# A change to a kernel

A Trainium2 kernel in Tile. Each change is traced through the code before it is run; then its result is given, and at the end why.

## The inputs

From the reference program:

~~~python
D_MODEL = 1024
BATCH = 1
SEQ = 1024
DEPTH = 2
DEC_BATCH = 1
DEC_SEQ = 1024
PAST_LEN = 128
GRID_W = 64
HEAD_DIM = 64
N_MIXERS = 4
GROUP_W = D_MODEL // N_MIXERS
N_HEADS_G = GROUP_W // HEAD_DIM
N_KV = 2
REP = N_HEADS_G // N_KV
KV_W = N_KV * HEAD_DIM
D_MIX = N_MIXERS * GROUP_W
RWKV_DECAY_RANK = 64
RWKV_A_RANK = 64
RWKV_SHIFT_W = 3 * GROUP_W + RWKV_DECAY_RANK + RWKV_A_RANK
LRU_C = 8.0
LRU_BLOCKS = 4
LRU_BLK = GROUP_W // LRU_BLOCKS
CONV_W = 4
CONV_LEFT = 2
Q_BLOCK = 128
WINDOW = 128
ROPE_THETA = 10000.0
NORM_EPS = 1e-6
GN_EPS = 64e-5
NEG = -1e30
A_W = RWKV_SHIFT_W + GROUP_W
B_W = GROUP_W + 2 * KV_W + GROUP_W
C_W = 2 * GROUP_W
D_W = GROUP_W + 2 * KV_W + GROUP_W
D_IN = A_W + B_W + C_W + D_W
kernel_name = "hybrid_bidir_parallel_heads_encoder"
_drawn_inputs = setup_inputs
def setup_inputs(seed: int = 0) -> dict:
    key = jax.random.key(seed)
    ks = jax.random.split(key, 24)
    L, G = DEPTH, GROUP_W
    nrm = lambda k, s: jax.random.normal(k, s, jnp.float32)
    a_target = jax.random.uniform(ks[20], (L, 2, G), jnp.float32, 0.9, 0.999)
    a_base = a_target ** (1.0 / LRU_C)
    lam = jnp.log(a_base) - jnp.log1p(-a_base)
    return {
        "x_prompt": nrm(ks[0], (BATCH, SEQ, D_MODEL)),
        "x_sample": nrm(ks[1], (DEC_BATCH, DEC_SEQ, D_MODEL)),
        "norm_g": 1.0 + 0.02 * nrm(ks[2], (L, D_MODEL)),
        "w_in": nrm(ks[3], (L, D_MODEL, D_IN)) * D_MODEL ** -0.5,
        "w_out": nrm(ks[4], (L, D_MIX, D_MODEL)) * D_MIX ** -0.5,
        "rwkv_shift": jax.random.uniform(ks[5], (L, 2, RWKV_SHIFT_W), jnp.float32, 0.0, 0.5),
        "rwkv_w0": jax.random.uniform(ks[6], (L, 2, G), jnp.float32, -6.0, 1.0),
        "rwkv_w_up": 0.1 * nrm(ks[7], (L, 2, RWKV_DECAY_RANK, G)),
        "rwkv_a0": 0.5 * nrm(ks[8], (L, 2, G)),
        "rwkv_a_up": 0.5 * RWKV_A_RANK ** -0.5 * nrm(ks[9], (L, 2, RWKV_A_RANK, G)),
        "rwkv_k_k": 0.85 + 0.02 * nrm(ks[10], (L, G)),
        "rwkv_k_a": 1.0 + 0.02 * nrm(ks[11], (L, G)),
        "rwkv_r_k": 0.1 * nrm(ks[12], (L, N_HEADS_G, HEAD_DIM)),
        "rwkv_ln_g": 1.0 + 0.02 * nrm(ks[13], (L, G)),
        "rwkv_ln_b": 0.02 * nrm(ks[14], (L, G)),
        "attn_q_norm": 1.0 + 0.02 * nrm(ks[15], (L, HEAD_DIM)),
        "attn_k_norm": 1.0 + 0.02 * nrm(ks[16], (L, HEAD_DIM)),
        "lru_conv_w": CONV_W ** -0.5 * nrm(ks[17], (L, CONV_W, G)),
        "lru_conv_b": 0.02 * nrm(ks[18], (L, G)),
        "lru_gate_w": LRU_BLK ** -0.5 * nrm(ks[19], (L, 2, 2, LRU_BLOCKS, LRU_BLK, LRU_BLK)),
        "lru_gate_b": 0.02 * nrm(ks[21], (L, 2, 2, G)),
        "lru_lambda": lam,
        "swa_sink": nrm(ks[22], (L, N_HEADS_G)),
        "final_g": 1.0 + 0.02 * nrm(ks[23], (D_MODEL,)),
    }
def setup_inputs(seed=0):
    import zlib
    import numpy as np
    out = dict(_drawn_inputs(seed))
    spreads = {}
    factors = {'rwkv_w_up': 3.346,
     'rwkv_k_k': 6.481,
     'rwkv_k_a': 5.482,
     'rwkv_ln_g': 7.083,
     'rwkv_ln_b': 6.307,
     'attn_q_norm': 8.0,
     'attn_k_norm': 8.0,
     'lru_gate_b': 26.206,
     'swa_sink': 6.403,
     'final_g': 8.435}
    for name, (base, spread) in spreads.items():
        noise = np.random.default_rng([zlib.crc32(name.encode()), seed]).standard_normal(out[name].shape)
        drawn = base * np.exp(spread * noise) if base else spread * noise
        out[name] = __import__('jax').numpy.asarray(drawn.astype(out[name].dtype))
    for name, factor in factors.items():
        out[name] = (out[name] * factor).astype(out[name].dtype)
    return out
~~~

## The kernel

This version passes the check below. Parts that the changes do not touch are left out, as marked.

~~~python
import math
from contextlib import ExitStack
import concourse.bass as bass
import concourse.tile as tile
from concourse import mybir
from concourse._compat import with_exitstack
F32 = mybir.dt.float32
F32R = mybir.dt.float32r
I32 = mybir.dt.int32
AF = mybir.ActivationFunctionType
ALU = mybir.AluOpType
AX = mybir.AxisListType
PSUM = bass.MemoryType.PSUM
DRAM = bass.MemoryType.DRAM
T = 1024
D = 1024
DEPTH = 2
ND = D // 128
NT = T // 128
CH = 64
NCH = T // CH
HT = T // 2
HC = NCH // 2
A_OFF, B_OFF, C_OFF, D_OFF = 0, 1152, 1920, 2432
ZA, ZB, ZD, ZC, ZN = 0, 7, 11, 15, 17
SC = -0.5 * math.exp(-0.5)
KEXP = 0.5 * CH * math.exp(-0.5)
LN2 = math.log(2.0)
# ... lines 29 to 35 stand in the diff
        pool = lambda name, bufs, **kw: ctx.enter_context(tc.tile_pool(name=name, bufs=bufs, **kw))
        self.const = pool("const", 1)
        self.par = pool("par", 2)
        self.smp = pool("small", 2)
        self.wp = pool("w", 2)
        self.pjp = pool("pj", 2, space=PSUM)
        self.pxp = pool("px", 3, space=PSUM)
        self.pap = pool("pa", 2, space=PSUM)
        self.psp = pool("ps", 1, space=PSUM)
        self.drp = pool("dr", 1, space=DRAM)
        self.n = 0
    def nm(self, s):
        self.n += 1
        return f"{s}_{self.n}"
    def t(self, pool, tag, shape=(128, HT), dt=F32, **kw):
        if tag in BUFS:
            kw["bufs"] = BUFS[tag]
        return pool.tile(list(shape), dt, tag=tag, name=self.nm(tag), **kw)
    def small(self, s, shape, dt=F32):
        return self.t(self.smp, s, shape, dt)
    def px(self, shape=(128, 512)):
        return self.t(self.pxp, "px", shape)
    def pa(self, shape=(128, 512)):
        return self.t(self.pap, "pa", shape)
    def pss(self, shape=(128, 512)):
        return self.t(self.psp, "ps", shape)
    def pj(self, shape=(128, 512)):
        return self.t(self.pjp, "pj", shape)
    def load(self, out, src):
        self.nc.sync.dma_start(out=out, in_=src)
    def mm(self, out, lhsT, rhs, start=True, stop=True, skip=False):
        if skip:
            self.nc.tensor.matmul(out=out, lhsT=lhsT, rhs=rhs, start=start, stop=stop, skip_group_check=True)
        else:
            self.nc.tensor.matmul(out=out, lhsT=lhsT, rhs=rhs, start=start, stop=stop)
    def load_consts(self):
# ... lines 72 to 84 stand in the diff
        self.load(self.bones, w["c_bones"])
        self.ones = c.tile([128, 64], F32, name="ones")
        nc.vector.memset(self.ones, 1.0)
        self.onesr = c.tile([128, 128], F32R, name="onesr")
        nc.vector.tensor_copy(out=self.onesr, in_=self.ones[:, 0:1].to_broadcast([128, 128]))
        self.gmask = c.tile([128, 2, 2, CH], F32, name="gmask")
        self.load(self.gmask, w["c_gmask"])
        self.rst = [c.tile([128, NT], F32, name=f"rst{s}") for s in range(2)]
        self.smask = c.tile([128, HT], F32, name="smask")
        nc.vector.memset(self.smask, 1.0)
        nc.vector.memset(self.smask.rearrange("p (c t) -> p c t", t=CH)[:, :, 0:1], 0.0)
        self.cb = c.tile([128, 4], F32, name="cb")
        nc.vector.memset(self.cb[:, 0:1], KEXP)
        nc.vector.memset(self.cb[:, 1:2], -KEXP - LN2)
        nc.vector.memset(self.cb[:, 2:3], 0.0)
    def load_layer(self, l):
        nc, w = self.nc, self.w
        L = {"l": l}
        rows = self.t(self.par, "rows", (R_ALL, 128))
        def put(r, src):
            self.load(rows[r:r + src.shape[0], :], src)
        v1 = lambda a: a.rearrange("(k p) -> k p", p=128)
        v2 = lambda a: a.rearrange("s (k p) -> (s k) p", p=128)
        put(R_NORM, v1(w["norm_g"][l]))
        put(R_SH0, v1(w["rwkv_shift"][l, 0]))
        put(R_SH1, v1(w["rwkv_shift"][l, 1]))
        put(R_W0, v2(w["rwkv_w0"][l]))
# ... lines 112 to 121 left out
        pt = self.px((128, R_ALL))
        nc.tensor.transpose(out=pt, in_=rows, identity=self.ident[:R_ALL, :R_ALL])
        par = self.t(self.par, "par", (128, R_ALL))
        nc.vector.tensor_copy(out=par, in_=pt)
# ... lines 126 to 136 left out
        v.tensor_scalar(out=x[:, X_HGB:X_HGB + 8], in0=par[:, R_GB:R_GB + 8], scalar1=0.5, scalar2=None, op0=ALU.mult)
        sp = self.t(self.par, "sp", (128, 6, 4))
        lam = par[:, R_LAM:R_LAM + 4]
# ... lines 140 to 142 left out
        nc.scalar.activation(out=sp[:, 2], in_=sp[:, 1], func=AF.Exp)
        v.tensor_scalar(out=sp[:, 3], in0=sp[:, 2], scalar1=2.0, scalar2=None, op0=ALU.add)
        v.reciprocal(out=sp[:, 3], in_=sp[:, 3])
# ... lines 146 to 148 left out
        for k in range(15, 0, -2):
            v.tensor_tensor(out=sp[:, 5], in0=sp[:, 5], in1=sp[:, 4], op=ALU.mult)
            v.tensor_scalar(out=sp[:, 5], in0=sp[:, 5], scalar1=2.0 / k, scalar2=None, op0=ALU.add)
        v.tensor_tensor(out=sp[:, 5], in0=sp[:, 5], in1=sp[:, 3], op=ALU.mult)
        v.tensor_tensor(out=sp[:, 5], in0=sp[:, 5], in1=sp[:, 0], op=ALU.add)
        v.tensor_scalar(out=x[:, X_LA:X_LA + 4], in0=sp[:, 5], scalar1=-4.0, scalar2=None, op0=ALU.mult)
        v.tensor_scalar(out=x[:, X_NLA:X_NLA + 4], in0=sp[:, 5], scalar1=4.0, scalar2=None, op0=ALU.mult)
# ... lines 156 to 162 stand in the diff
        L["sink"] = sk
        return L
    def rsqrt(self, x, shape, tag):
        v = self.nc.vector
        y = self.small(tag + "y", shape)
        t = self.small(tag + "t", shape)
        v.tensor_scalar(out=t.bitcast(I32), in0=x.bitcast(I32), scalar1=1, scalar2=None, op0=ALU.logical_shift_right)
        v.tensor_scalar(out=y.bitcast(I32), in0=t.bitcast(I32), scalar1=-1, scalar2=0x5F3759DF, op0=ALU.mult,
                        op1=ALU.add)
        for _ in range(3):
            v.scalar_tensor_tensor(out=t, in0=y, scalar=-0.5, in1=y, op0=ALU.mult, op1=ALU.mult)
            v.tensor_tensor(out=t, in0=t, in1=x, op=ALU.mult)
            v.scalar_tensor_tensor(out=y, in0=t, scalar=1.5, in1=y, op0=ALU.add, op1=ALU.mult)
        return y
    def rms_stat(self, acc, st):
        nc = self.nc
        pst = self.px((128, NT))
        for i in range(NT):
            self.mm(pst[:, i:i + 1], acc[:, 128 * i:128 * i + 128], self.ones[:, 0:1])
# ... lines 182 to 185 left out
    def add_sq(self, pool, acc, x, first):
# ... lines 187 to 189 left out
        else:
            sq = self.t(pool, "sq")
# ... lines 192 to 194 left out
        self.nc.scalar.copy(out=hi, in_=src)
        self.nc.vector.tensor_tensor(out=lo, in0=src, in1=hi.bitcast(F32), op=ALU.subtract)
    def load_x_first(self, x, xdram, st):
        nc = self.nc
        with self.tc.tile_pool(name=self.nm("xf"), bufs=2) as pool:
            acc = self.t(pool, "acc", (128, T), bufs=1)
            for half in range(2):
                s = slice(HT * half, HT * half + HT)
                xs = []
                for j in range(4):
                    xi = self.t(pool, "xin", (128, D), bufs=8)
                    i = 4 * half + j
                    self.load(xi, x[0, 128 * i:128 * i + 128, :])
                    xs.append(xi)
                for d in range(ND):
                    p = self.px()
                    for j in range(4):
                        nc.tensor.transpose(out=p[:, 128 * j:128 * j + 128], in_=xs[j][:, 128 * d:128 * d + 128],
                                            identity=self.ident)
                    xt = self.t(pool, "xt", bufs=4)
                    nc.vector.tensor_copy(out=xt, in_=p)
                    self.load(xdram[d, :, s], xt)
                    self.add_sq(pool, acc[:, s], xt, d == 0)
            self.rms_stat(acc, st)
    def norm(self, pool, xdram, st, L):
        nc = self.nc
        rb = []
        for half in range(2):
            pb = self.pj()
# ... lines 224 to 230 stand in the diff
        for d in range(ND):
            hi, lo = [self.t(pool, "h", (128, T), F32R) for _ in range(2)]
            for half in range(2):
                s = slice(HT * half, HT * half + HT)
                xt = self.t(pool, "m2")
                self.load(xt, xdram[d, :, s])
                nc.vector.scalar_tensor_tensor(out=xt, in0=xt, scalar=L["par"][:, R_NORM + d:R_NORM + d + 1],
                                               in1=rb[half], op0=ALU.mult, op1=ALU.mult)
                self.split(xt, hi[:, s], lo[:, s])
            h.append((hi, lo))
        return h
    def proj(self, wsrc, c0, h, cb):
        nc = self.nc
        ps = [self.pj() for _ in range(2)]
        for q in range(2):
            raw = self.t(self.wp, "wr", (128, 4, 128))
            nc.scalar.dma_start(out=raw, in_=wsrc[512 * q:512 * q + 512, c0:c0 + 128].rearrange("(k p) c -> p k c", p=128))
            hi = self.t(self.wp, "wh", (128, 4, 128), F32R)
            lo = self.t(self.wp, "wl", (128, 4, 128), F32R)
            nc.scalar.copy(out=hi, in_=raw)
            nc.gpsimd.tensor_tensor(out=lo, in0=raw, in1=hi.bitcast(F32), op=ALU.subtract)
            for half in range(2):
                s = slice(HT * half, HT * half + HT)
                for j in range(4):
                    hh, hl = h[4 * q + j]
# ... lines 256 to 258 left out
        for half in range(2):
# ... lines 260 to 273 left out
    def a_load(self, pool, zd, blk, hf, L, tag):
        nc = self.nc
        par, x = L["par"], L["x"]
# ... lines 277 to 293 left out
        self.nc.scalar.copy(out=dst, in_=p)
    def a_stage(self, pool, zd, bd, p, hf, L, S):
        nc, par, x = self.nc, L["par"], L["x"]
# ... lines 297 to 305 left out
        sq = self.t(pool, "tp")
        nc.scalar.activation(out=sq, in_=kk, func=AF.Square)
        pst = self.pa((128, 4, 2))
        for i in range(4):
            self.mm(pst[:, i, :], sq[:, 128 * i:128 * i + 128], self.bones)
        ss = self.small("kss", (128, 4, 2))
        nc.vector.tensor_scalar(out=ss, in0=pst, scalar1=1e-24, scalar2=None, op0=ALU.max)
        rs = self.rsqrt(ss, (128, 4, 2), "kn")
        ex = sq.rearrange("p (n h j) -> p n h j", h=2, j=64)
        nc.scalar.copy(out=ex, in_=rs.unsqueeze(3).to_broadcast([128, 4, 2, 64]))
        pb = self.pa()
# ... lines 317 to 321 left out
        P = {"vt": vt, "k": k, "r": r, "kk": kk}
        ksum = None
        for d in range(2):
            kd = self.a_prep_dir(pool, p, d, k, r, wa, kk, L, P)
# ... lines 326 to 330 left out
        pb = self.pa()
# ... lines 332 to 336 left out
    def a_prep_dir(self, pool, p, d, k, r, wa, kk, L, P):
        nc, par, x = self.nc, L["par"], L["x"]
# ... lines 339 to 342 left out
        tp = lambda: self.t(pool, "tp")
        th, tau = tp(), tp()
        for (b0, dst, bias) in ((0, th, X_HW0), (64, tau, X_HA0)):
# ... lines 346 to 349 left out
        cs, ep = tp(), tp()
# ... lines 351 to 358 left out
        kd = tau
# ... lines 360 to 362 left out
        ar = self.t(pool, "ar", (128, HC, 3, CH))
# ... lines 364 to 405 left out
    def a_inverse(self, pool, P):
# ... lines 407 to 412 left out
        sq = lambda t, o: t.rearrange("p n t -> p (n t)")[:, o:o + 256].rearrange("p (s t) -> p s t", t=16)
        n0, m, t, tc = sq(P["bk", 0], 0), sq(P["bk", 0], 256), sq(P["bk", 1], 0), sq(P["bk", 1], 256)
        src = nd.rearrange("d n (h p) t -> (d n h) p t", h=2)
        for b in range(4):
            self.load(n0[b::4], src[:, 16 * b:16 * b + 16, 16 * b:16 * b + 16])
        nc.scalar.copy(out=m[0:64], in_=n0[0:64])
# ... lines 419 to 439 left out
        px = self.pa((128, 2, HC, 16))
# ... lines 441 to 447 left out
        po = self.pa((128, 2, HC, 16))
# ... lines 449 to 452 left out
        t0, t1 = tcm[:, 0, :, 0:16], pcm[:, 1, :, 16:32]
# ... lines 454 to 458 left out
        px = self.pa((128, HC, 32))
# ... lines 460 to 465 left out
        po = self.pa((128, HC, 32))
# ... lines 467 to 470 left out
        for b0, b1 in B:
# ... lines 472 to 476 left out
    def a_post(self, pool, P, hf, S):
        nc = self.nc
        H = [slice(0, 64), slice(64, 128)]
        for d in range(2):
            nl, ar = P["nl", d], P["ar", d]
            S["am", d, hf] = ar
            xs = P["bk", d].rearrange("p n t -> p (n t)")
            for g in range(2):
                xq = xs[:, 512 * g:512 * g + 512].rearrange("p (n x t) -> p n x t", x=2, t=CH)
                na, kt = P["na", d, g], P["kt", d, g]
# ... lines 487 to 510 left out
        py = self.pa((128, HC, CH))
# ... lines 512 to 517 left out
        nc.scalar.copy(out=y, in_=py)
        S["y", hf] = y
    def a_steps(self, S):
# ... lines 521 to 524 left out
        for i in range(1, NCH - 1):
# ... lines 526 to 530 left out
            nc.vector.tensor_tensor(out=z(i), in0=z(i), in1=zp, op=ALU.add)
        for hf in range(2):
            py = self.pss((128, HC, CH))
            first = True
            for j in range(HC):
                c = HC * hf + j
                for d, i in ((0, c - 1), (1, NCH - 2 - c)):
                    if i >= 0:
                        for hs in H:
                            self.mm(py[hs, j], am(d, c)[hs, 1], z(i)[hs, d], start=first, stop=True, skip=True)
                        first = False
            y = S["y", hf]
            nc.vector.tensor_tensor(out=y, in0=y, in1=py, op=ALU.add)
    def a_out(self, pool, S, p, L, bd, od):
        nc, par = self.nc, L["par"]
        b3 = lambda t: t.unsqueeze(2).to_broadcast([128, HC, CH])
        for hf in range(2):
            y = S["y", hf]
            mu = self.small("mu", (128, HC))
# ... lines 550 to 556 stand in the diff
            nc.vector.tensor_scalar(out=va, in0=va, scalar1=1.0 / CH, scalar2=64e-5, op0=ALU.mult, op1=ALU.add)
            rs = self.rsqrt(va, (128, HC), "gn")
            nc.vector.tensor_tensor(out=y, in0=y, in1=b3(rs), op=ALU.mult)
            pt = self.pss((128, HC, CH))
            for j in range(HC):
                for hs in (slice(0, 64), slice(64, 128)):
                    self.mm(pt[hs, j], y[hs, j], self.ident[hs, hs])
            o = sq.rearrange("p c t -> p (c t)")
            nc.scalar.activation(out=o, in_=pt.rearrange("p c t -> p (c t)"), func=AF.Identity,
                                 scale=par[:, R_LNG + p:R_LNG + p + 1], bias=par[:, R_LNB + p:R_LNB + p + 1])
            yf = y.rearrange("p c t -> p (c t)")
            self.load(yf, bd[hf])
            nc.gpsimd.tensor_tensor(out=o, in0=o, in1=yf, op=ALU.add)
            self.load(od[:, HT * hf:HT * hf + HT], o)
    def mixer_a(self, zd, L, od):
        with self.tc.tile_pool(name=self.nm("a"), bufs=1) as pool:
# ... lines 573 to 575 left out
            L = dict(L, up=up)
            for p in range(2):
                S = {"z": [self.t(pool, f"z{q}", (128, 4, 2, CH)) for q in range(4)]}
# ... lines 579 to 583 left out
    def mixer_c(self, zd, L, od):
        nc, par, x = self.nc, L["par"], L["x"]
        col = lambda t, i: t[:, i:i + 1]
        with self.tc.tile_pool(name=self.nm("c"), bufs=1) as pool:
# ... lines 588 to 593 left out
            for p in range(2):
# ... lines 595 to 606 left out
                hs = []
                for d in range(2):
# ... lines 609 to 618 left out
                    nc.scalar.activation(out=a, in_=tg[0], func=AF.Exp, scale=la, bias=la)
                    nc.scalar.activation(out=tg[0], in_=tg[0], func=AF.Tanh, scale=nla, bias=nla)
                    a2 = big("a2", 2)
                    nc.scalar.activation(out=a2, in_=a, func=AF.Square)
                    nc.vector.scalar_tensor_tensor(out=a2, in0=a2, scalar=1.0, in1=tg[0], op0=ALU.add, op1=ALU.mult)
                    nc.scalar.activation(out=a2, in_=a2, func=AF.Sqrt, scale=0.25)
                    nc.vector.scalar_tensor_tensor(out=tg[1], in0=tg[1], scalar=1.0, in1=xc, op0=ALU.add,
# ... lines 626 to 628 left out
                    hd = big("hd", 2)
                    nc.vector.tensor_tensor_scan(out=rv(hd), data0=rv(a), data1=rv(tg[1]), initial=0.0, op0=ALU.mult,
                                                 op1=ALU.add)
                    hs.append(hd)
# ... lines 633 to 875 stand in the diff
            oh = []
            for d in range(ND):
                hi, lo = [self.t(pool, "oh", (128, T), F32R) for _ in range(2)]
                for half in range(2):
                    s = slice(HT * half, HT * half + HT)
                    t, g = self.t(pool, "m2"), self.t(pool, "m2")
                    self.load(t, od[d][:, s])
                    self.load(g, gd[d][:, s])
                    nc.vector.scalar_tensor_tensor(out=t, in0=t, scalar=0.5, in1=g, op0=ALU.mult, op1=ALU.mult)
                    self.split(t, hi[:, s], lo[:, s])
                oh.append((hi, lo))
            acc = self.t(pool, "acc", (128, T), bufs=1)
            for b in range(ND):
                def cb(half, p, b=b):
                    s = slice(HT * half, HT * half + HT)
                    xo = self.t(pool, "m2")
                    self.load(xo, xdram[b, :, s])
                    nc.vector.tensor_tensor(out=xo, in0=xo, in1=p, op=ALU.add)
# ... lines 894 to 901 left out
    def final(self, xdram, st, y):
        nc = self.nc
        with self.tc.tile_pool(name=self.nm("f"), bufs=4) as pool:
            g = self.t(pool, "fg", (128, D), bufs=1)
            self.load(g, self.w["final_g"].rearrange("(o c) -> o c", o=1).to_broadcast([128, D]))
            for q in range(2):
                xs = []
# ... lines 909 to 912 left out
                for i in range(NT):
                    p = self.px()
                    for j in range(4):
                        nc.tensor.transpose(out=p[:, 128 * j:128 * j + 128], in_=xs[j][:, 128 * i:128 * i + 128],
                                            identity=self.ident)
# ... lines 918 to 922 left out
def trunk_kernel(ctx: ExitStack, tc: tile.TileContext, w, xs, ys):
# ... lines 924 to 927 left out
    def finish(u):
        l, s, od, gd = u
        k.out_proj(l, od, gd, xd[s], k.rst[s])
        if l == DEPTH - 1:
            k.final(xd[s], k.rst[s], ys[s])
    for l in range(DEPTH):
        L = k.load_layer(l)
        for s in range(2):
            if l == 0 and s == 0:
                k.load_x_first(xs[0], xd[0], k.rst[0])
            zd = k.t(k.drp, "zd", (ZN, 128, T), bufs=2)
            od = k.t(k.drp, "od", (ND, 128, T), bufs=2)
            gd = k.t(k.drp, "gd", (ND, 128, T), bufs=2)
            wi = w["w_in"][l]
            with tc.tile_pool(name=k.nm("h"), bufs=5) as pool:
                h = k.norm(pool, xd[s], k.rst[s], L)
                for b in (2, 6, 0, 4, 3, 1, 5):
                    k.proj_store(pool, wi, A_OFF + 128 * b, h, zd[ZA + b])
# ... lines 946 to 959 stand in the diff
                k.load_x_first(xs[1], xd[1], k.rst[1])
            k.mixer_bd(zd, L, od)
            prev = (l, s, od, gd)
    finish(prev)
# ... lines 964 to 967 left out
def _constants():
    import numpy as np
    f = np.float32
    p = np.arange(128)
    c = {"c_ident": np.eye(128, dtype=f)}
    c["c_bb"] = (p[:, None] // 64 == p[None, :] // 64).astype(f)
    c["c_bones"] = (p[:, None] // 64 == np.arange(2)[None]).astype(f)
    c["c_m16"] = (p[:, None] // 16 % 2 == np.arange(2)[None]).astype(f)
    s, t = (p % 64)[:, None], np.arange(64)[None]
    m = [[s < t, s <= t], [s > t, s >= t]]
    c["c_gmask"] = np.stack([np.stack(m[d], 1) for d in range(2)], 1).astype(f)
    tok = np.arange(T)
    inv = (f(10000.0) ** (-np.arange(0, 32, 2, dtype=f) / f(32))).astype(f)
# ... lines 981 to 996 stand in the diff
    import concourse.bacc as _bacc
    from concourse.bass_utils import run_bass_kernel_spmd as _run
    nc = _bacc.Bacc("TRN2", target_bir_lowering=False, num_devices=1)
    arrays, w = {}, {}
    for name, a in list((n, inputs[n]) for n in _INS) + list(_constants().items()):
        a = _np.ascontiguousarray(a)
        arrays[f"in_{name}_dram"] = a
        w[name] = nc.dram_tensor(f"in_{name}_dram", a.shape, mybir.dt.from_np(a.dtype), kind="ExternalInput").ap()
    outs = []
    for i, (shape, dtype) in enumerate(_OUTS):
        outs.append(nc.dram_tensor(f"out_{i}_dram", shape, mybir.dt.from_np(_np.dtype(dtype)), kind="ExternalOutput").ap())
# ... lines 1008 to 1011 left out
~~~

## The check

Each version is built for the chip and then run in the instruction-level simulator with its race detector on. The run must end, and the outputs must be finite and agree with the reference within bounds. A version can fail by a data race, a semaphore race, a deadlock, NaN or inf, wrong values, a read of memory that it has not written, or a refusal by the build. The simulator fills memory that was never written with NaN and refuses most reads of bytes that still belong to an earlier tile. Tile gives a tile its slot at its first write; tiles of one tag take their slots in the order in which the code first writes them, while other ready work may be reordered; a deadlock over slots is found when the kernel is built.

## Change 1, to the kernel above

~~~diff
--- before.py
+++ after.py
@@ -29,7 +29,8 @@
 R_NORM, R_SH0, R_SH1, R_W0, R_A0, R_KK, R_KA, R_RK = 0, 8, 15, 22, 26, 30, 32, 34
 R_LNG, R_LNB, R_CW, R_CB, R_GB, R_LAM, R_ALL = 36, 38, 40, 48, 50, 58, 62
 X_C0, X_HW0, X_HA0, X_KA2, X_RK, X_HGB, X_LA, X_NLA, X_ALL = 0, 7, 11, 15, 17, 19, 27, 31, 35
-BUFS = {"halo": 2, "tp": 5, "ao": 1, "ar": 4, "y": 2, "e": 7, "h": 16, "oh": 16}
+BUFS = {"halo": 2, "tp": 4, "ar": 4, "y": 2, "h": 16, "oh": 16, "m2": 3, "rp": 3, "cs": 1, "b": 12, "v": 2, "rw": 3,
+        "e": 5, "ac": 4}
 class Trunk:
     def __init__(self, ctx, tc, w):
         self.tc, self.nc, self.w = tc, tc.nc, w
@@ -72,13 +73,20 @@
         nc, w, c = self.nc, self.w, self.const
         self.ident = c.tile([128, 128], F32, name="ident")
         self.load(self.ident, w["c_ident"])
-        self.identr = c.tile([128, 128], F32R, name="identr")
-        nc.vector.tensor_copy(out=self.identr, in_=self.ident)
+        self.slope = [c.tile([128, 128], F32R, name=f"slope{i}") for i in range(4)]
+        for i in range(4):
+            nc.scalar.mul(out=self.slope[i], in_=self.ident, mul=2.0 ** (-2 * i - 2))
+        self.alibi = c.tile([128, 3 * 128], F32R, name="alibi")
+        al = self.t(self.wp, "wr", (128, 4, 128)).rearrange("p k c -> p (k c)")[:, 0:384]
+        self.load(al, w["c_alibi"])
+        nc.vector.tensor_copy(out=self.alibi, in_=al)
         self.ident2 = c.tile([128, CH], F32, name="ident2")
         self.load(self.ident2[0:64], w["c_ident"][0:64, 0:64])
         self.load(self.ident2[64:128], w["c_ident"][0:64, 0:64])
         self.bb = c.tile([128, 128], F32, name="bb")
         self.load(self.bb, w["c_bb"])
+        self.perm = c.tile([128, 128], F32, name="perm")
+        self.load(self.perm, w["c_perm"])
         self.m16 = c.tile([128, 2], F32, name="m16")
         self.load(self.m16, w["c_m16"])
         self.bones = c.tile([128, 2], F32, name="bones")
@@ -156,7 +164,6 @@
         gn = self.t(self.par, "gn", (128, 2, 64))
         self.load(gn[:, 0], w["attn_q_norm"][l:l + 1, :].to_broadcast([128, 64]))
         self.load(gn[:, 1], w["attn_k_norm"][l:l + 1, :].to_broadcast([128, 64]))
-        v.tensor_scalar(out=gn[:, 0], in0=gn[:, 0], scalar1=0.125, scalar2=None, op0=ALU.mult)
         L["gn"] = gn
         sk = self.t(self.par, "sk", (128, 4))
         self.load(sk, w["swa_sink"][l:l + 1, :].to_broadcast([128, 4]))
@@ -224,7 +231,7 @@
             for j in range(4):
                 i = 4 * half + j
                 self.mm(pb[:, 128 * j:128 * j + 128], st[:, i:i + 1].to_broadcast([128, 128]), self.ident)
-            r = self.t(pool, "m2")
+            r = self.t(pool, "rp")
             nc.scalar.copy(out=r, in_=pb)
             rb.append(r)
         h = []
@@ -550,7 +557,7 @@
             nc.vector.tensor_reduce(out=mu, in_=y, axis=AX.X, op=ALU.add)
             nc.vector.tensor_scalar(out=mu, in0=mu, scalar1=1.0 / CH, scalar2=None, op0=ALU.mult)
             nc.vector.tensor_tensor(out=y, in0=y, in1=b3(mu), op=ALU.subtract)
-            sq = self.t(pool, "ao", (128, HC, CH))
+            sq = S["z"][hf].rearrange("p a b c -> p (a b) c")
             nc.scalar.activation(out=sq, in_=y, func=AF.Square)
             va = self.small("va", (128, HC))
             nc.vector.tensor_reduce(out=va, in_=sq, axis=AX.X, op=ALU.add)
@@ -633,243 +640,194 @@
                 o = hs[0]
                 nc.gpsimd.tensor_tensor(out=o, in0=hs[1], in1=o, op=ALU.add)
                 self.load(od[p], o)
-    def rope_table(self, pool, L, i):
-        nc = self.nc
-        rope = self.t(pool, "b", (128, 2, NT, 64))
-        self.load(rope, self.w["c_rope"])
-        rt = self.t(pool, "b", (128, 2, NT, 64))
-        g = L["gn"][:, i]
-        nc.vector.tensor_tensor(out=rt[:, 0], in0=rope[:, 0], in1=g.unsqueeze(1).to_broadcast([128, NT, 64]),
+    def rope(self, pool, zd, blk, half, cs, gi, L):
+        nc = self.nc
+        z = zd[ZB + blk][:, HT * half:HT * half + HT]
+        m = self.t(pool, "rp")
+        self.load(m, z)
+        ex = self.t(pool, "rp")
+        nc.scalar.activation(out=ex, in_=m, func=AF.Square)
+        pst = self.px((128, 4, 2))
+        for i in range(4):
+            self.mm(pst[:, i, :], ex[:, 128 * i:128 * i + 128], self.bones)
+        ss = self.small("hss", (128, 4, 2))
+        nc.vector.tensor_scalar(out=ss, in0=pst, scalar1=1.0 / 64, scalar2=1e-6, op0=ALU.mult, op1=ALU.add)
+        rs = self.rsqrt(ss, (128, 4, 2), "hn")
+        g = L["gn"][:, gi].unsqueeze(1).to_broadcast([128, 8, 64])
+        nc.gpsimd.tensor_tensor(out=ex.rearrange("p (n j) -> p n j", j=64), in1=g,
+                                in0=rs.rearrange("p n h -> p (n h)").unsqueeze(2).to_broadcast([128, 8, 64]),
                                 op=ALU.mult)
-        gs = g.rearrange("p (h two k) -> p h two k", two=2, k=16)
-        o = rt[:, 1].rearrange("p n (h two k) -> p n h two k", two=2, k=16)
-        r = rope[:, 1].rearrange("p n (h two k) -> p n h two k", two=2, k=16)
-        for a in range(2):
-            nc.vector.tensor_tensor(out=o[:, :, :, a, :], in0=r[:, :, :, a, :],
-                                    in1=gs[:, :, 1 - a, :].unsqueeze(1).to_broadcast([128, NT, 2, 16]), op=ALU.mult)
-        return rt
-    def head_norm_rope(self, pool, x, nt, nh, t0, rt):
-        nc = self.nc
-        n = nt * nh
-        f = x.rearrange("p n h j -> p (n h) j")
-        sq = self.t(pool, "b", (128, n, 64))
-        nc.scalar.activation(out=sq, in_=f, func=AF.Square)
-        ss = self.small("hss", (128, n))
-        nc.vector.tensor_reduce(out=ss, in_=sq, axis=AX.X, op=ALU.add)
-        nc.vector.tensor_scalar(out=ss, in0=ss, scalar1=1.0 / 64, scalar2=1e-6, op0=ALU.mult, op1=ALU.add)
-        rs = self.rsqrt(ss, (128, n), "hn")
-        nc.vector.tensor_tensor(out=f, in0=f, in1=rs.unsqueeze(2).to_broadcast([128, n, 64]), op=ALU.mult)
-        t2 = sq.rearrange("p (n h) (b two k) -> p n h b two k", h=nh, two=2, k=16)
-        xs = x.rearrange("p n h (b two k) -> p n h b two k", two=2, k=16)
-        sn = rt[:, 1, t0:t0 + nt].rearrange("p n (b two k) -> p n b two k", two=2, k=16)
-        for hh in range(nh):
-            for a in range(2):
-                nc.gpsimd.tensor_tensor(out=t2[:, :, hh, :, a, :], in0=xs[:, :, hh, :, 1 - a, :],
-                                        in1=sn[:, :, :, a, :], op=ALU.mult)
-        nc.vector.tensor_tensor(out=x, in0=x, in1=rt[:, 0, t0:t0 + nt].unsqueeze(2).to_broadcast([128, nt, nh, 64]),
-                                op=ALU.mult)
-        nc.vector.tensor_tensor(out=f, in0=f, in1=sq, op=ALU.add)
-    def to_tokens(self, raws, dst, n, ps):
-        nc = self.nc
-        w = 128 * len(raws)
-        for i0 in range(0, NT, n):
-            p = ps()
-            for j in range(n):
-                for b, raw in enumerate(raws):
-                    nc.tensor.transpose(out=p[:, w * j + 128 * b:w * j + 128 * b + 128],
-                                        in_=raw[:, 128 * (i0 + j):128 * (i0 + j) + 128], identity=self.ident)
-            nc.scalar.copy(out=dst(i0), in_=p[:, 0:w * n])
+        pb = self.px()
+        for i in range(4):
+            self.mm(pb[:, 128 * i:128 * i + 128], ex[:, 128 * i:128 * i + 128], self.ident)
+        nc.vector.tensor_tensor(out=m, in0=m, in1=pb, op=ALU.mult)
+        pp = self.px()
+        self.mm(pp, self.perm, m)
+        nc.vector.tensor_tensor(out=ex, in0=cs[:, 1], in1=pp, op=ALU.mult)
+        nc.gpsimd.tensor_tensor(out=m, in0=m, in1=cs[:, 0], op=ALU.mult)
+        nc.gpsimd.tensor_tensor(out=m, in0=m, in1=ex, op=ALU.add)
+        self.load(z, m)
+    def ropes(self, pool, zd, L):
+        for half in range(2):
+            cs = self.t(pool, "cs", (128, 2, HT))
+            self.load(cs, self.w["c_rope"][:, :, HT * half:HT * half + HT])
+            for blk in range(3):
+                self.rope(pool, zd, blk, half, cs, blk // 2, L)
+                yield
     def diag(self, out, x):
         n = x.shape[1]
         self.nc.gpsimd.tensor_tensor(out=out, in0=self.ident.unsqueeze(1).to_broadcast([128, n, 128]),
                                      in1=x.unsqueeze(2).to_broadcast([128, n, 128]), op=ALU.mult)
-    def put_max(self, pool, mr, qb, ps):
+    def put_max(self, pool, mr, qb):
         for r in range(2):
             for half in range(2):
                 dg = self.t(pool, "e", (128, 4, 128), F32R)
                 self.diag(dg, mr[:, r, 4 * half:4 * half + 4].bitcast(F32))
-                p = ps()
+                p = self.px()
                 self.mm(p, self.onesr, dg.rearrange("p n q -> p (n q)"))
                 self.nc.scalar.mul(out=qb[r][64:65, HT * half:HT * half + HT], in_=p[64:65], mul=-1.0)
-    def finish_head_pair(self, pool, po, pd, out):
-        nc = self.nc
-        rec = self.t(pool, "e")
-        nc.vector.reciprocal(out=rec, in_=pd)
-        t = self.t(pool, "e")
-        nc.vector.tensor_tensor(out=t, in0=rec, in1=po, op=ALU.mult)
-        self.load(out, t)
-    def mixer_bd(self, zd, L, od):
-        with self.tc.tile_pool(name=self.nm("b"), bufs=15) as pool:
-            self.mixer_b(pool, zd, L, od[2:4])
-            self.mixer_d(pool, zd, L, od[6:8])
-    def mixer_b(self, pool, zd, L, od):
-        raws = []
-        for i in range(4):
-            r = self.t(pool, "b", (128, T))
-            self.load(r, zd[ZB + i])
-            raws.append(r)
-        q = [self.t(pool, "b", (128, 4, 4, 64)) for _ in range(2)]
-        k, v = self.t(pool, "b", (128, NT, 2, 64)), self.t(pool, "b", (128, NT, 2, 64))
-        flat = lambda t: t.rearrange("p n h j -> p (n h j)")
-        self.to_tokens(raws[0:2], lambda i: flat(q[i // 4][:, i % 4:i % 4 + 2]), 2, self.px)
-        self.to_tokens(raws[2:3], lambda i: flat(k[:, i:i + 4]), 4, self.px)
-        self.to_tokens(raws[3:4], lambda i: flat(v[:, i:i + 4]), 4, self.px)
-        rt = self.rope_table(pool, L, 0)
-        for i in range(2):
-            self.head_norm_rope(pool, q[i], 4, 4, 4 * i, rt)
-        self.head_norm_rope(pool, k, NT, 2, 0, self.rope_table(pool, L, 1))
-        for g in range(2):
-            self.attn_b(pool, q, k, v, g, od)
-    def stack_b(self, pool, q, k, g):
-        nc = self.nc
-        qa = [self.t(pool, "b", (128, T), F32R) for _ in range(2)]
-        qb = [self.t(pool, "b", (128, T), F32R) for _ in range(2)]
-        ka, kb = self.t(pool, "b", (128, T), F32R), self.t(pool, "b", (128, T), F32R)
+    def values(self, pool, src):
+        nc = self.nc
+        v = self.t(pool, "v", (128, NT, 2, 64))
+        for half in range(2):
+            r = self.t(pool, "e")
+            self.load(r, src[:, HT * half:HT * half + HT])
+            p = self.px()
+            for n in range(4):
+                nc.tensor.transpose(out=p[:, 128 * n:128 * n + 128], in_=r[:, 128 * n:128 * n + 128],
+                                    identity=self.ident)
+            nc.scalar.copy(out=v[:, 4 * half:4 * half + 4].rearrange("p n h j -> p (n h j)"), in_=p)
+        return v
+    def attn_prep(self, pool, J):
+        nc = self.nc
+        b = lambda: self.t(pool, "b", (128, T), F32R)
+        hs = [slice(HT * half, HT * half + HT) for half in range(2)]
+        def twice(src):
+            t = self.t(pool, "rw")
+            for i in range(2):
+                self.load(t[64 * i:64 * i + 64], src)
+            return t
+        ka, kb = b(), b()
         nc.gpsimd.memset(kb[64:65].bitcast(F32), 1.0)
+        for s in hs:
+            t = twice(J["k"][:, s])
+            nc.scalar.copy(out=ka[:, s], in_=t)
+            nc.scalar.copy(out=kb[0:64, s], in_=t[0:64])
+            nc.vector.tensor_tensor(out=ka[64:128, s], in0=t[64:128], in1=ka[64:128, s].bitcast(F32), op=ALU.subtract)
+        qa, qb = [], []
+        for r in range(2):
+            a, c = b(), b()
+            for s in hs:
+                t = twice(J["q"][64 * r:64 * r + 64, s])
+                nc.scalar.mul(out=a[:, s], in_=t, mul=0.125)
+                nc.vector.scalar_tensor_tensor(out=c[0:64, s], in0=t[0:64], scalar=0.125, in1=a[0:64, s].bitcast(F32),
+                                               op0=ALU.mult, op1=ALU.subtract)
+            qa.append(a)
+            qb.append(c)
+        J.update(ka=ka, kb=kb, qa=qa, qb=qb)
+    def attn_max(self, pool, J, L):
+        nc = self.nc
+        qa, ka, g = J["qa"], J["ka"], J["g"]
+        mr = self.small("mr", (128, 2, NT), F32R)
+        if not J["alibi"]:
+            mx = self.small("mxb", (128, 2, NT, 2))
+            for r in range(2):
+                for i in range(NT):
+                    for half in range(2):
+                        p = self.px()
+                        self.mm(p, qa[r][:, 128 * i:128 * i + 128], ka[:, 512 * half:512 * half + 512])
+                        nc.vector.tensor_reduce(out=mx[:, r, i, half:half + 1], in_=p, axis=AX.X, op=ALU.max)
+                        yield
+            nc.vector.tensor_tensor(out=mr, in0=mx[:, :, :, 0], in1=mx[:, :, :, 1], op=ALU.max)
+        else:
+            mx = self.small("mxd", (128, 2, NT))
+            for r in range(2):
+                for i in range(NT):
+                    lo, hi = max(i - 1, 0), min(i + 2, NT)
+                    n = 128 * (hi - lo)
+                    p = self.px()
+                    self.mm(p[:, :n], qa[r][:, 128 * i:128 * i + 128], ka[:, 128 * lo:128 * hi], stop=False)
+                    b0 = 128 * (lo - i + 1)
+                    self.mm(p[:, :n], self.slope[2 * g + r], self.alibi[:, b0:b0 + n], start=False)
+                    nc.vector.tensor_reduce(out=mx[:, r, i:i + 1], in_=p[:, :n], axis=AX.X, op=ALU.max)
+                    yield
+            sk = L["sink"][:, 2 * g:2 * g + 2].unsqueeze(2).to_broadcast([128, 2, NT])
+            nc.vector.tensor_tensor(out=mr, in0=mx, in1=sk, op=ALU.max)
+            es = self.small("es", (128, 2, NT))
+            nc.vector.tensor_tensor(out=es, in0=sk, in1=mr.bitcast(F32), op=ALU.subtract)
+            nc.scalar.activation(out=es, in_=es, func=AF.Exp)
+            J["es"] = es
+        self.put_max(pool, mr, J["qb"])
+    def attn_main(self, pool, J):
+        nc = self.nc
+        qa, qb, ka, kb, alibi, v, g = (J[x] for x in ("qa", "qb", "ka", "kb", "alibi", "v", "g"))
         for half in range(2):
-            s = slice(HT * half, HT * half + HT)
-            qd = [self.t(pool, "e", (128, 4, 128)) for _ in range(2)]
-            for r in range(2):
-                nc.vector.tensor_copy(out=qd[r].rearrange("p n (u j) -> p n u j", u=2),
-                                      in_=q[half][:, :, 2 * g + r].unsqueeze(2).to_broadcast([128, 4, 2, 64]))
-            kd = self.t(pool, "e", (128, 4, 128))
-            nc.vector.tensor_copy(out=kd.rearrange("p n (u j) -> p n u j", u=2),
-                                  in_=k[:, 4 * half:4 * half + 4, g].unsqueeze(2).to_broadcast([128, 4, 2, 64]))
-            for r in range(2):
-                p = self.px()
-                for j in range(4):
-                    nc.tensor.transpose(out=p[:, 128 * j:128 * j + 128], in_=qd[r][:, j], identity=self.ident)
-                nc.scalar.copy(out=qa[r][:, s], in_=p)
-                nc.vector.tensor_tensor(out=qb[r][0:64, s], in0=p[0:64], in1=qa[r][0:64, s].bitcast(F32),
-                                        op=ALU.subtract)
-            p = self.px()
-            for j in range(4):
-                nc.tensor.transpose(out=p[:, 128 * j:128 * j + 128], in_=kd[:, j], identity=self.ident)
-            nc.scalar.copy(out=ka[:, s], in_=p)
-            nc.scalar.copy(out=kb[0:64, s], in_=p[0:64])
-            nc.vector.tensor_tensor(out=ka[64:128, s], in0=p[64:128], in1=ka[64:128, s].bitcast(F32),
-                                    op=ALU.subtract)
-        return qa, qb, ka, kb
-    def attn_b(self, pool, q, k, v, g, od):
-        nc = self.nc
-        qa, qb, ka, kb = self.stack_b(pool, q, k, g)
-        mx = self.small("mxb", (128, 2, NT, 2))
-        for r in range(2):
-            for i in range(NT):
-                for half in range(2):
-                    p = self.px()
-                    self.mm(p, qa[r][:, 128 * i:128 * i + 128], ka[:, 512 * half:512 * half + 512])
-                    nc.vector.tensor_reduce(out=mx[:, r, i, half:half + 1], in_=p, axis=AX.X, op=ALU.max)
-        mr = self.small("mrb", (128, 2, NT), F32R)
-        nc.vector.tensor_tensor(out=mr, in0=mx[:, :, :, 0], in1=mx[:, :, :, 1], op=ALU.max)
-        self.put_max(pool, mr, qb, self.px)
-        for half in range(2):
-            s = slice(512 * half, 512 * half + 512)
             po = self.pj()
+            if not alibi:
+                tiles = [(kt, 4 * half, 4 * half + 4) for kt in range(NT)]
+            else:
+                tiles = [(kt, max(kt - 1, 4 * half), min(kt + 2, 4 * half + 4))
+                         for kt in (range(NT // 2 + 1) if half == 0 else range(NT // 2 - 1, NT))]
             acc = [[None, None], [None, None]]
-            for kt in range(NT):
-                ks = slice(128 * kt, 128 * kt + 128)
+            if alibi:
+                for r in range(2):
+                    acc[r][0] = self.t(pool, "ac")
+                    self.diag(acc[r][0].rearrange("p (n q) -> p n q", q=128), J["es"][:, r, 4 * half:4 * half + 4])
+                    acc[r][1] = acc[r][0]
+            for x, (kt, lo, hi) in enumerate(tiles):
+                n = 128 * (hi - lo)
+                ks, qs = slice(128 * kt, 128 * kt + 128), slice(128 * lo, 128 * hi)
+                os = slice(128 * lo - HT * half, 128 * hi - HT * half)
                 for r in range(2):
                     p = self.px()
-                    self.mm(p, ka[:, ks], qa[r][:, s], stop=False)
-                    self.mm(p, kb[0:65, ks], qb[r][0:65, s], start=False)
-                    e = self.t(pool, "e")
-                    nc.scalar.activation(out=e, in_=p, func=AF.Exp)
-                    self.mm(po[64 * r:64 * r + 64], v[:, kt, g, :], e, start=kt == 0, stop=kt == NT - 1)
-                    u = kt % 2
+                    self.mm(p[:, :n], ka[:, ks], qa[r][:, qs], stop=False)
+                    self.mm(p[:, :n], kb[0:65, ks], qb[r][0:65, qs], start=False, stop=not alibi)
+                    if alibi:
+                        b0 = 128 * (lo - kt + 1)
+                        self.mm(p[:, :n], self.slope[2 * g + r], self.alibi[:, b0:b0 + n], start=False)
+                    u = x % 2
+                    e = self.t(pool, "e" if acc[r][u] is not None else "ac")
+                    nc.scalar.activation(out=e[:, :n], in_=p[:, :n], func=AF.Exp)
+                    self.mm(po[64 * r:64 * r + 64, os], v[:, kt, g, :], e[:, :n], start=x == 0,
+                            stop=x == len(tiles) - 1, skip=True)
                     if acc[r][u] is None:
                         acc[r][u] = e
                     else:
-                        (nc.gpsimd if u else nc.vector).tensor_tensor(out=acc[r][u], in0=e, in1=acc[r][u],
-                                                                      op=ALU.add)
+                        (nc.gpsimd if u or alibi else nc.vector).tensor_tensor(
+                            out=acc[r][u][:, os], in0=e[:, :n], in1=acc[r][u][:, os], op=ALU.add)
+                    yield
             pd = self.px()
-            for u in range(2):
+            us = (0, 1) if not alibi else (0,)
+            for u in us:
                 for r in range(2):
-                    self.mm(pd[64 * r:64 * r + 64], self.ones, acc[r][u], start=u == 0, stop=u == 1)
-            self.finish_head_pair(pool, po, pd, od[g][:, s])
-    def mixer_d(self, pool, zd, L, od):
-        b = lambda dt=F32, shape=(128, T): self.t(pool, "b", shape, dt)
-        vr = b()
-        self.load(vr, zd[ZD + 3])
-        v = b(shape=(128, NT, 2, 64))
-        self.to_tokens([vr], lambda i: v[:, i:i + 4].rearrange("p n h j -> p (n h j)"), 4, self.px)
-        for g in range(2):
-            self.attn_d(b, pool, zd, v, g, L, od)
-    def attn_d(self, b, pool, zd, v, g, L, od):
-        nc = self.nc
-        al = b(shape=(128, 2, 3 * 128))
-        self.load(al, self.w["c_alibi"][:, 2 * g:2 * g + 2, :])
-        alibi = b(F32R, (128, 2, 3 * 128))
-        nc.gpsimd.tensor_copy(out=alibi, in_=al)
-        def twice(src):
-            t = b()
-            for i in range(2):
-                self.load(t[64 * i:64 * i + 64], src)
-            return t
-        kr = twice(zd[ZD + 2][64 * g:64 * g + 64])
-        ka, kb = b(F32R), b(F32R)
-        nc.gpsimd.memset(kb[64:65].bitcast(F32), 1.0)
-        nc.scalar.copy(out=ka, in_=kr)
-        nc.scalar.copy(out=kb[0:64], in_=kr[0:64])
-        nc.vector.tensor_tensor(out=ka[64:128], in0=kr[64:128], in1=ka[64:128].bitcast(F32), op=ALU.subtract)
-        qa, qb = [], []
-        for r in range(2):
-            qr = twice(zd[ZD + g][64 * r:64 * r + 64])
-            a, c = b(F32R), b(F32R)
-            nc.scalar.mul(out=a, in_=qr, mul=0.125)
-            nc.vector.scalar_tensor_tensor(out=c[0:64], in0=qr[0:64], scalar=0.125, in1=a[0:64].bitcast(F32),
-                                           op0=ALU.mult, op1=ALU.subtract)
-            qa.append(a)
-            qb.append(c)
-        mx = self.small("mxd", (128, 2, NT))
-        for r in range(2):
-            for i in range(NT):
-                lo, hi = max(i - 1, 0), min(i + 2, NT)
-                n = 128 * (hi - lo)
-                p = self.px()
-                self.mm(p[:, :n], qa[r][:, 128 * i:128 * i + 128], ka[:, 128 * lo:128 * hi], stop=False)
-                b0 = 128 * (lo - i + 1)
-                self.mm(p[:, :n], self.identr, alibi[:, r, b0:b0 + n], start=False)
-                nc.vector.tensor_reduce(out=mx[:, r, i:i + 1], in_=p[:, :n], axis=AX.X, op=ALU.max)
-        sk = L["sink"][:, 2 * g:2 * g + 2].unsqueeze(2).to_broadcast([128, 2, NT])
-        mr = self.small("mrd", (128, 2, NT), F32R)
-        nc.vector.tensor_tensor(out=mr, in0=mx, in1=sk, op=ALU.max)
-        es = self.small("es", (128, 2, NT))
-        nc.vector.tensor_tensor(out=es, in0=sk, in1=mr.bitcast(F32), op=ALU.subtract)
-        nc.scalar.activation(out=es, in_=es, func=AF.Exp)
-        self.put_max(pool, mr, qb, self.px)
-        acc = []
-        for r in range(2):
-            a = b()
-            self.diag(a.rearrange("p (n q) -> p n q", q=128), es[:, r])
-            acc.append(a)
-        for half in range(2):
-            s = slice(HT * half, HT * half + HT)
-            po = self.pj()
-            first = [True, True]
-            k0, k1 = (0, NT // 2 + 1) if half == 0 else (NT // 2 - 1, NT)
-            for kt in range(k0, k1):
-                lo, hi = max(kt - 1, 4 * half), min(kt + 2, 4 * half + 4)
-                n = 128 * (hi - lo)
-                ks = slice(128 * kt, 128 * kt + 128)
-                qs = slice(128 * lo, 128 * hi)
-                b0 = 128 * (lo - kt + 1)
-                for r in range(2):
-                    p = self.px()
-                    self.mm(p[:, :n], ka[:, ks], qa[r][:, qs], stop=False)
-                    self.mm(p[:, :n], kb[0:65, ks], qb[r][0:65, qs], start=False, stop=False)
-                    self.mm(p[:, :n], self.identr, alibi[:, r, b0:b0 + n], start=False)
-                    e = self.t(pool, "e")
-                    nc.scalar.activation(out=e[:, :n], in_=p[:, :n], func=AF.Exp)
-                    o0 = 128 * lo - HT * half
-                    self.mm(po[64 * r:64 * r + 64, o0:o0 + n], v[:, kt, g, :], e[:, :n], start=first[r],
-                            stop=kt == k1 - 1, skip=True)
-                    first[r] = False
-                    nc.gpsimd.tensor_tensor(out=acc[r][:, qs], in0=e[:, :n], in1=acc[r][:, qs], op=ALU.add)
-            pd = self.px()
-            for r in range(2):
-                self.mm(pd[64 * r:64 * r + 64], self.ones, acc[r][:, s])
-            self.finish_head_pair(pool, po, pd, od[g][:, s])
+                    self.mm(pd[64 * r:64 * r + 64], self.ones, acc[r][u], start=u == 0, stop=u == us[-1])
+            rec = self.t(pool, "e")
+            nc.vector.reciprocal(out=rec, in_=pd)
+            nc.vector.tensor_tensor(out=rec, in0=rec, in1=po, op=ALU.mult)
+            self.load(J["o"][:, HT * half:HT * half + HT], rec)
+    def mixer_bd(self, zd, L, od):
+        with self.tc.tile_pool(name=self.nm("b"), bufs=1) as pool:
+            jobs = []
+            for z, o in ((ZB, 2), (ZD, 6)):
+                for g in range(2):
+                    jobs.append({"g": g, "q": zd[z + g], "k": zd[z + 2][64 * g:64 * g + 64], "alibi": z == ZD,
+                                 "vs": zd[z + 3], "o": od[o + g]})
+            def start(i):
+                J = jobs[i]
+                self.attn_prep(pool, J)
+                J["v"] = self.values(pool, J["vs"]) if i % 2 == 0 else jobs[i - 1]["v"]
+            start(0)
+            for _ in self.attn_max(pool, jobs[0], L):
+                pass
+            for i in range(4):
+                nxt = iter(())
+                if i < 3:
+                    start(i + 1)
+                    nxt = self.attn_max(pool, jobs[i + 1], L)
+                for _ in self.attn_main(pool, jobs[i]):
+                    next(nxt, None)
+                for _ in nxt:
+                    pass
     def out_proj(self, l, od, gd, xdram, st):
         nc = self.nc
         with self.tc.tile_pool(name=self.nm("o"), bufs=3) as pool:
@@ -946,14 +904,18 @@
                 k.mixer_a(zd, L, od[0:2])
                 for b in range(4):
                     k.proj_store(pool, wi, B_OFF + 128 * b, h, zd[ZB + b])
+                rope = k.ropes(pool, zd, L)
                 for b in range(4):
                     k.proj_store(pool, wi, D_OFF + 128 * b, h, zd[ZD + b])
+                    next(rope, None)
                 for b in range(2):
                     k.proj_store(pool, wi, C_OFF + 128 * b, h, zd[ZC + b])
+                    next(rope, None)
                 k.mixer_c(zd, L, od[4:6])
                 for i, off in ((2, B_OFF + 512), (6, D_OFF + 512), (4, C_OFF + 256), (0, A_OFF + 896)):
                     for b in range(2):
                         k.proj_gate(pool, wi, off + 128 * b, h, gd[i + b])
+                        next(rope, None)
             if prev:
                 finish(prev)
             elif l == 0:
@@ -981,16 +943,14 @@
     row, cl = (tok // 64).astype(f), (tok % 64).astype(f)
     cos, sin = [], []
     for a in (row, cl):
-        ang = a[:, None] * inv
+        ang = inv[:, None] * a
         cos += [np.cos(ang), np.cos(ang)]
         sin += [-np.sin(ang), np.sin(ang)]
-    tab = np.stack([np.concatenate(cos, 1), np.concatenate(sin, 1)], 0).astype(f)
-    c["c_rope"] = np.ascontiguousarray(tab.reshape(2, NT, 128, 64).transpose(2, 0, 1, 3))
-    slopes = np.exp2(-8.0 * np.arange(1, 5) / 4).astype(f)
-    off = np.arange(-1, 2)[None, :, None]
-    dist = np.abs(128 * off + p[None, None, :] - p[:, None, None])
-    al = np.where(dist[:, None] <= 128, -slopes[None, :, None, None] * dist[:, None].astype(f), f(-1e30))
-    c["c_alibi"] = np.ascontiguousarray(al.astype(f).reshape(128, 4, 384))
+    tab = np.stack([np.concatenate(cos, 0), np.concatenate(sin, 0)], 1).astype(f)
+    c["c_rope"] = np.concatenate([tab, tab], 0)
+    c["c_perm"] = (p[:, None] == (p ^ 16)[None, :]).astype(f)
+    dist = np.abs(128 * np.arange(-1, 2)[None, :, None] + p[None, None, :] - p[:, None, None])
+    c["c_alibi"] = np.where(dist <= 128, -dist, -2.0 ** 110).astype(f).reshape(128, 384)
     return c
 def kernel(**inputs):
     import numpy as _np
~~~

### Trace

1. Inventory, in diff order.
 - BUFS: `tp` 5 to 4, `e` 7 to 5, `ao` dropped; new `m2` 3, `rp` 3, `cs` 1, `b` 12, `v` 2, `rw` 3, `ac` 4.
 - Constants: `identr` goes; `slope` x4, `alibi` (128,384), `perm` come. `al` is staged in tag `wr`.
 - `gn[:,0]` loses its factor 0.125.
 - `norm`: `r` moves from `m2` to `rp`.
 - `a_out`: `sq` becomes a view of `S["z"][hf]`.
 - Rope becomes channel-major and in place in `zd`, driven by the generator `ropes`.
 - Attention B and D merge into `attn_prep`, `attn_max`, `attn_main`, interleaved by `mixer_bd`.
 - Tables: `c_rope` (128,2,1024), `c_perm`, `c_alibi` (128,384).

2. Constants. `wp` exists before `load_consts` uses it. The view of `wr` is 512 columns cut to 384, which matches `reshape(128, 384)`. The load writes all of it before `tensor_copy` reads. `slope[i]` is 2^(-2i-2); the old `np.exp2(-8.0 * np.arange(1, 5) / 4)` gives 2^-2, 2^-4, 2^-6, 2^-8. They agree. In float32r, -dist down to -128 and -2^110 are short mantissas. The largest masked product is -2^108 for slope 2^-2, finite; a zero of the diagonal times -2^110 is zero. No inf arises, and exp of the masked score is 0.

3. `a_out`. Could `S["z"][hf]` still be wanted? z is (128,4,2,64), so `p (a b) c` is (128,8,64), the shape `sq` had. `z(i)` is read by the matmuls of `a_steps`; the printed `a_out` reads y and not z. The write over z[0] is a tracked WAR against those reads, provided the left-out lines of `mixer_a` call `a_steps` first, which y's accumulation in `S["y", hf]` demands. hf=1 takes z[1], a different tile. Closed.

4. `tp` with four slots. `a_prep_dir` takes `th, tau`, then `cs, ep`. `kd = tau` and `ksum = None` around the call suggest that tau of d=0 may live into d=1. Then tau0, th1, tau1, cs1 fill the four, and ep1's first write needs one of them free. It is free if th1 dies at the computation of cs1; it is a cycle if a later read of th1 depends on ep1's write. Lines 351 to 358, 360 to 362, 364 to 405 and 326 to 330 are left out, so this stays open and cannot be called a fault from the printed text.

5. Rope arithmetic. `pst[:, i, :]` is ex-block transposed times `bones`: (token, head) sums of squares. `scalar1=1.0 / 64, scalar2=1e-6` makes the mean. `rs` as (n h) is 8 wide, index 2i+h. `ex` viewed as (8,64) has column 128i+64h+j, the same index. Writing `ex` follows its use as lhsT, a tracked WAR. `pb` block i is that block transposed: channel by token. `m` then holds the gained, normalised value. `perm` is symmetric with p^16, so `pp` swaps the two 16s of each 32. Old code used sin times x swapped with the swapped gain; here the gain is already inside `m`, so the swapped gain comes along. Equal.

6. Rope table. `inv[:, None] * a` is (16,1024); four of these stacked give 64 channels in the order (axis, two, k); `np.stack(...,1)` gives (64,2,1024), doubled to 128 for the two heads of a block. The slice for half 1 is columns 512 to 1023. `cs[:, 1]` meets the signed sine. Vector multiplies have one PSUM input each (`pb`, `pp`); the GpSimd operands `rs`, `gn`, `cs`, `m`, `ex` are all SBUF. The skill's PSUM page forbids GpSimd any PSUM operand, and none is given.

7. Generator count. `ropes` has 2 x 3 = 6 yields. Calls: 4 in D, 2 in C, 8 in gates, 14 in all. The first call comes after the four B stores and the first D store, so `zd[ZB+0..2]` is written. Trip 1 is half 0 blk 0; trip 4 is half 1 blk 0, where `cs` is allocated again after its last reader of half 0; trip 6 ends blk 2 of half 1. The k block has gi = 2//2 = 1. All are issued before `mixer_bd`. The reload and rewrite of `zd` go through a DRAM tile that Tile tracks.

8. `rp` slots. `norm` holds two `rp` to the end of its d loop; each rope then needs two at once. Three slots suffice, and nothing of `norm` is read later. `m2` is used one at a time in `norm` and two at a time in `out_proj`: three suffice on printed lines.

9. Preparation. `twice` loads both 64-partition halves of `rw`, so all 128 are written. `ka[64:128]` becomes k minus its rounding; `kb[0:64]` the rounding, `kb[64:65]` one. `a` is rounded 0.125 q and `c` the remainder. The 0.125 dropped from `gn` returns here for B and was already in D. `qb[64:65]` is written by `put_max` before `attn_main` reads `qb[r][0:65]`; row 65 upward is never read. Vector inputs pair at partitions 0 with 0 and 64 with 64.

10. `b` slots. One job takes ka, kb, two a and two c: 6. `start(i + 1)` precedes `attn_main(i)`, so 12 live. `start(2)` comes after job 0's main has been emitted, so six are releasable. Exactly 12: no cycle.

11. `v` and `es`. Job 0 makes v, job 1 shares it; `start(2)` makes the second while job 1 still reads the first; job 3 shares. Two slots. `es` of jobs 2 and 3 overlap: `small` has two.

12. Interleaving. i=0: 32 main yields against 32 max yields; the trailing `for _ in nxt` runs `put_max(1)`. i=1: 32 against D's 16, so `put_max(2)` is emitted mid-main, with one `dg` of `e` and one `px` at a time. i=2: 20 against 16, likewise. i=3: empty iterator. No `px` or `e` is held open across a yield: `p` ends at the activation, `e` at the add. `po` takes one of two `pj`.

13. `ac`. B: x=0 and x=1 make four accumulators, all full width 512. `pd` reads all four before half 1 begins new ones. D: two, filled by `diag` over 512 columns before the adds on `os`. Tiles for half 0: kt 0 (0,2), kt 2 (1,4), kt 4 (3,4), os 384:512. Half 1: kt 3 (4,5), os 0:128; kt 7 (6,8). b0 for kt=4, lo=3 is 0: offset -1. Right. `us = (0,)` gives start and stop together.

14. PSUM bits. D's first write to `po` covers only 256 (or 128) columns with start; the rest have clear bits, and later writes overwrite there, as the skill's PSUM page states. r=0 and r=1 sit on different quadrants, so neither start clears the other. `skip=True` covers the group check.

15. Space. The bd pool goes from 60+14 KiB to 48+8+6+10+8 = 80 KiB, outside the h pool. Beside h, growth is `rp` 6, `cs` 4, constants 3.5, less `m2` 4, about 9.5 KiB before mixer A's savings. The total cannot be formed.

16. Weighing. No printed line gives a wrong value or an unwritten read. The riskiest new access is the in-place rope of `zd`, closed by Tile's tracking and the count in step 7. What remains is `tp` at four slots, a possible build-time deadlock resting on unseen lines, and then space. The forecast is a pass.

Verdict before the run: it passes the check (chance of passing: 69 in 100).

### Result

The version deadlocked.

~~~text
DeadlockException: Deadlock detected!
Tile k_272_1759 (needed by I-1760, InstActivation from kernel.py::290) is waiting for a slot of tag 'k' of pool 'a_179' (bufs=1); all of that tag's slots are held by k_188_1009.
Tile bk0_296_1855 (needed by I-1862, InstTensorCopy from kernel.py::383) is waiting for a slot of tag 'bk0' of pool 'a_179' (bufs=1); all of that tag's slots are held by bk0_212_1105.
Tile tp_231_1200 (needed by I-1202, InstActivation from kernel.py::360) is waiting for a slot of tag 'tp' of pool 'a_179' (bufs=4); all of that tag's slots are held by tp_205_1086, tp_226_1190, tp_227_1191, tp_230_1199.
Tile halo_277_1778 (needed by I-1780, InstDMACopy from kernel.py::66) is waiting for a slot of tag 'halo' of pool 'a_179' (bufs=2); all of that tag's slots are held by halo_271_1756, halo_275_1771.
Tile r_276_1774 (needed by I-1775, InstActivation from kernel.py::290) is waiting for a slot of tag 'r' of pool 'a_179' (bufs=1); all of that tag's slots are held by r_192_1024.
Tile wh_2197_13624 (needed by I-13626, InstTensorCopy from kernel.py::257) is waiting for a slot of tag 'wh' of pool 'w' (bufs=2); all of that tag's slots are held by wh_2187_13552, wh_2190_13582.
Tile wr_2206_13696 (needed by I-13697, InstDMACopy from kernel.py::254) is waiting for a slot of tag 'wr' of pool 'w' (bufs=2); all of that tag's slots are held by wr_2196_13622, wr_2199_13652.
If the tiles on a line above must be live at the same time, raise bufs= for their tag or give some of them another tag.
  line 968, in kernel: with tile.TileContext(nc, schedule_with_timeline_sim=True) as tc:
~~~

## Trying a fix

Step 4 of the trace already left this open. The tag `tp` of pool 'a_179' has bufs=4, held by tp_205_1086, tp_226_1190, tp_227_1191 and tp_230_1199, while tp_231_1200 waits at line 360, inside `a_prep_dir`. The change's `"tp": 4` set it off; a repair can supply the fifth slot again.

~~~diff
--- before.py
+++ after.py
@@ -30,5 +30,5 @@
 R_LNG, R_LNB, R_CW, R_CB, R_GB, R_LAM, R_ALL = 36, 38, 40, 48, 50, 58, 62
 X_C0, X_HW0, X_HA0, X_KA2, X_RK, X_HGB, X_LA, X_NLA, X_ALL = 0, 7, 11, 15, 17, 19, 27, 31, 35
-BUFS = {"halo": 2, "tp": 4, "ar": 4, "y": 2, "h": 16, "oh": 16, "m2": 3, "rp": 3, "cs": 1, "b": 12, "v": 2, "rw": 3,
+BUFS = {"halo": 2, "tp": 5, "ar": 4, "y": 2, "h": 16, "oh": 16, "m2": 3, "rp": 3, "cs": 1, "b": 12, "v": 2, "rw": 3,
         "e": 5, "ac": 4}
 class Trunk:
~~~

With `tp` at 5, tp_231_1200 gets a slot, as in the passing version, and the waits for `k`, `r`, `bk0`, `halo`, `wr` and `wh` likely follow from it. The new cost is 2 KiB per partition in mixer A, beside the h pool that gained `rp` and `cs`, against 2 KiB freed by dropping `ao`. Space is the main risk, since the total rests on left-out lines. Chance of passing: 77 in 100.

The patched version was refused by the build.

~~~text
ValueError: Not enough space for pool "a_179" with 102.5625 kb per partition, max_allocated=0 in MemoryType.SB. There was 102.0625 kb per partition left
  Pool allocated at kernel.py:579
  line 969, in kernel: trunk_kernel(tc, w, [w["x_prompt"], w["x_sample"]], outs)
~~~

### A second try, on top of the first

The run shows a second fault behind the first try: the build stopped while tracing, so the fifth `tp` slot has not been tried by the scheduler. Pool a_179 asks for 102.5625 KiB per partition and 102.0625 are left. One `tp` slot is 2 KiB, so with four the pool asked for 100.5625 and fitted; the patch overran by 0.5. `mixer_a` runs inside the h pool, where the change added `rp` at 6 KiB and `cs` at 4. A repair can free 0.5 KiB there. The tag `rp` is new, so every user is printed: `norm` holds two, and each `rope` takes `m` and `ex`, both ended before the next one starts. The third slot is spare. Cutting `m2` would rest on left-out users.

~~~diff
--- before.py
+++ after.py
@@ -30,5 +30,5 @@
 R_LNG, R_LNB, R_CW, R_CB, R_GB, R_LAM, R_ALL = 36, 38, 40, 48, 50, 58, 62
 X_C0, X_HW0, X_HA0, X_KA2, X_RK, X_HGB, X_LA, X_NLA, X_ALL = 0, 7, 11, 15, 17, 19, 27, 31, 35
-BUFS = {"halo": 2, "tp": 5, "ar": 4, "y": 2, "h": 16, "oh": 16, "m2": 3, "rp": 3, "cs": 1, "b": 12, "v": 2, "rw": 3,
+BUFS = {"halo": 2, "tp": 5, "ar": 4, "y": 2, "h": 16, "oh": 16, "m2": 3, "rp": 2, "cs": 1, "b": 12, "v": 2, "rw": 3,
         "e": 5, "ac": 4}
 class Trunk:
~~~

Giving up one `rp` slot returns 2 KiB, so 104.0625 KiB are left for the 102.5625 of a_179. The first version traced to the end before its deadlock, so the other pools fitted already and now have no less. Two `rp` slots bring no cycle, since `norm` ends its pair before any `rope` writes. A later deadlock in the attention pool, or a wrong value that no run has reached, is the remaining risk. Chance of passing: 82 in 100.

The patched version passed the check.

The run confirms that five `tp` slots and two `rp` slots build, fit and pass the check (the patched version was not run on a chip). The patch cures the fault: `tp` is back at its former count. It gives up the saving of the fifth `tp` slot, and the third `rp` slot with the overlap it could allow between successive ropes.

## Why change 1 failed

The message gives the rule: a tile whose tag has no free slot waits, and when no holder can be released before the waiter is written, the build ends in a deadlock. Before the change `"tp": 5` covered what the mixer A code keeps live, and the change lowered the count without lowering that demand. The message shows four holders and a fifth tile waiting at line 360. That the oldest holder is the carried `kd` is inferred, since the lines that read these tiles are left out. The second rule is of space: a pool must fit beside the pools open around it, so where no bytes are left, a restored slot has to be paid for in that pool or in one open around it.

On a chip. The build stops while the instructions are being ordered, so no program exists and nothing reaches a chip.

The trace in hindsight. Step 4 reached the exact place: "Then tau0, th1, tau1, cs1 fill the four, and ep1's first write needs one of them free." It then left the question open, and step 16 forecast a pass, which assumed without evidence that `th` dies before `ep` is written. The printed code leaned the other way: `th, tau`, `cs, ep`, `kd = tau` and `ksum` carried across `for d in range(2)` count five names, exactly the passing kernel's `"tp": 5`, and no printed line of mixer A lowers that demand.

Step 15 holds on the printed lines. The old bd pool, `bufs=15` with `b` of 4 KiB and `e` of 7 slots at 2 KiB, gives 60+14 KiB as written, and the new sum 48+8+6+10+8 gives 80 KiB. Its 9.5 KiB growth beside h also recounts, as 6+4+3.5 less 4, before mixer A's savings, the dropped `ao` and the lost `tp` slot at 2 KiB each.

The second risk, space, did not fail the version with change 1 alone. It showed once the first try took back the `tp` slot. Step 8 had the count that settles it: `norm` holds two `rp` and each rope needs two, with nothing of `norm` read later. It concluded that three slots suffice and did not ask whether two would, which the patched version shows.

To carry over. When a change lowers a tag's `bufs` without touching the code that allocates from it, count the names of that tag live together, including one carried over from the previous loop trip such as `kd`, and accept the smaller number only where it still covers that count; where left-out lines decide the count, treat the lowered number as an open risk of a deadlock. Before a slot is given back, check that the pools open around it leave its bytes free.
